# Hand-ordered first projection group with split x/weight loads, constant loads moved to the sync queue and later ticks, and a reordered three-product matmul helper for plain groups

A Trainium2 kernel in Tile, reviewed for correctness before it was run.

## The reference

~~~python
import math
import jax, jax.numpy as jnp
from jax import lax
import numpy as np
D_MODEL = 2048
BATCH = 1
SEQ = 256
DEPTH = 2
N_MIXERS = 2
N_HEADS = 8
HEAD_DIM_QK = 128
HEAD_DIM_V = 256
Q_BLOCK = 128
D_RNN = D_MODEL
N_RNN_BLOCKS = 8
RNN_BLOCK = D_RNN // N_RNN_BLOCKS
CONV_WIDTH = 4
RG_C = 8.0
D_FF = 4 * D_MODEL
D_PLE = 256
N_ATTN = (DEPTH + 1) // 2
N_REC = DEPTH // 2
EPS = 1e-6
kernel_name = 'hybrid_diffattn_rglru_sqrelu_ple'
def rmsnorm(x, g):
    xf = x.astype(jnp.float32)
    y = xf * lax.rsqrt(jnp.mean(xf * xf, axis=-1, keepdims=True) + EPS)
    return (y * g.astype(jnp.float32)).astype(x.dtype)
def lambda_init(layer_idx):
    return 0.8 - 0.6 * math.exp(-0.3 * layer_idx)
def diff_attention(xn, w_qkv, g_q, g_k, lam_q1, lam_k1, lam_q2, lam_k2, g_sub, w_o, lam0):
    B, S, _ = xn.shape
    nq = N_HEADS * 2 * HEAD_DIM_QK
    qkv = xn @ w_qkv
    q, k, v = jnp.split(qkv, [nq, 2 * nq], axis=-1)
    q = rmsnorm(q.reshape(B, S, N_HEADS, 2, HEAD_DIM_QK), g_q)
    k = rmsnorm(k.reshape(B, S, N_HEADS, 2, HEAD_DIM_QK), g_k)
    v = v.reshape(B, S, N_HEADS, HEAD_DIM_V)
    lam = (jnp.exp(jnp.sum(lam_q1.astype(jnp.float32) * lam_k1.astype(jnp.float32)))
           - jnp.exp(jnp.sum(lam_q2.astype(jnp.float32) * lam_k2.astype(jnp.float32)))
           + lam0)
    slopes = jnp.exp2(-8.0 * jnp.arange(1, N_HEADS + 1, dtype=jnp.float32) / N_HEADS)
    scale = HEAD_DIM_QK ** -0.5
    n_blk = S // Q_BLOCK
    qb = q.reshape(B, n_blk, Q_BLOCK, N_HEADS, 2, HEAD_DIM_QK).transpose(1, 0, 2, 3, 4, 5)
    k_pos = jnp.arange(S)
    def block(args):
        q_blk, start = args
        s = jnp.einsum('bqhcd,bkhcd->bhcqk', q_blk, k,
                       preferred_element_type=jnp.float32) * scale
        q_pos = start + jnp.arange(Q_BLOCK)
        dist = (q_pos[:, None] - k_pos[None, :]).astype(jnp.float32)
        s = s - slopes[None, :, None, None, None] * dist
        s = jnp.where(dist >= 0, s, -jnp.inf)
        pr = jax.nn.softmax(s, axis=-1)
        attn = pr[:, :, 0] - lam * pr[:, :, 1]
        return jnp.einsum('bhqk,bkhd->bqhd', attn, v,
                          preferred_element_type=jnp.float32)
    o = lax.map(block, (qb, jnp.arange(n_blk) * Q_BLOCK))
    o = o.transpose(1, 0, 2, 3, 4).reshape(B, S, N_HEADS, HEAD_DIM_V)
    o = rmsnorm(o, g_sub) * (1.0 - lam0)
    return o.reshape(B, S, N_HEADS * HEAD_DIM_V).astype(xn.dtype) @ w_o
def rglru_block(xn, w_in, conv_w, conv_b, w_ga, b_ga, w_gx, b_gx, lam, w_o):
    B, S, _ = xn.shape
    u = xn @ w_in
    gate, xr = jnp.split(u, 2, axis=-1)
    y = jax.nn.gelu(gate, approximate=True)
    xc = lax.conv_general_dilated(
        xr, conv_w[:, None, :].astype(xr.dtype), window_strides=(1,),
        padding=[(CONV_WIDTH - 1, 0)], dimension_numbers=('NWC', 'WIO', 'NWC'),
        feature_group_count=D_RNN) + conv_b
    xb = xc.reshape(B, S, N_RNN_BLOCKS, RNN_BLOCK)
    r = jax.nn.sigmoid((jnp.einsum('bsni,nij->bsnj', xb, w_ga).reshape(B, S, D_RNN)
                        + b_ga).astype(jnp.float32))
    ig = jax.nn.sigmoid((jnp.einsum('bsni,nij->bsnj', xb, w_gx).reshape(B, S, D_RNN)
                         + b_gx).astype(jnp.float32))
    log_a = -RG_C * r * jax.nn.softplus(-lam.astype(jnp.float32))
    a = jnp.exp(log_a)
    b = jnp.sqrt(-jnp.expm1(2.0 * log_a)) * (ig * xc.astype(jnp.float32))
    def combine(left, right):
        a1, b1 = left
        a2, b2 = right
        return a1 * a2, a2 * b1 + b2
    _, h = lax.associative_scan(combine, (a, b), axis=1)
    return (h.astype(xn.dtype) * y) @ w_o
def sqrelu_mlp(xn, w_up, w_down):
    return jnp.square(jax.nn.relu(xn @ w_up)) @ w_down
def setup_inputs(seed: int = 0) -> dict:
    key = jax.random.key(seed)
    ks = jax.random.split(key, 32)
    f32 = jnp.float32
    D, H, DK, DV = D_MODEL, N_HEADS, HEAD_DIM_QK, HEAD_DIM_V
    def nrm(k, shape, scale):
        return jax.random.normal(k, shape, f32) * scale
    def gain(k, shape):
        return 1.0 + 0.05 * jax.random.normal(k, shape, f32)
    a_c = jax.random.uniform(ks[20], (N_REC, D_RNN), f32, 0.9, 0.999)
    s = a_c ** (1.0 / RG_C)
    lam_rec = jnp.log(s) - jnp.log1p(-s)
    return {
        'x': jax.random.normal(ks[0], (BATCH, SEQ, D), f32),
        'p': jax.random.normal(ks[1], (DEPTH, BATCH, SEQ, D_PLE), f32),
        'g_mix': gain(ks[2], (DEPTH, D)),
        'g_mlp': gain(ks[3], (DEPTH, D)),
        'g_ple': gain(ks[4], (DEPTH, D)),
        'w_qkv': nrm(ks[5], (N_ATTN, D, 4 * H * DK + H * DV), D ** -0.5),
        'g_q': gain(ks[6], (N_ATTN, DK)),
        'g_k': gain(ks[7], (N_ATTN, DK)),
        'lam_q1': nrm(ks[8], (N_ATTN, DK), 0.1),
        'lam_k1': nrm(ks[9], (N_ATTN, DK), 0.1),
        'lam_q2': nrm(ks[10], (N_ATTN, DK), 0.1),
        'lam_k2': nrm(ks[11], (N_ATTN, DK), 0.1),
        'g_sub': gain(ks[12], (N_ATTN, DV)),
        'w_o_attn': nrm(ks[13], (N_ATTN, H * DV, D), (H * DV) ** -0.5),
        'w_in_rec': nrm(ks[14], (N_REC, D, 2 * D_RNN), D ** -0.5),
        'conv_w': nrm(ks[15], (N_REC, CONV_WIDTH, D_RNN), CONV_WIDTH ** -0.5),
        'conv_b': nrm(ks[16], (N_REC, D_RNN), 0.01),
        'w_gate_a': nrm(ks[17], (N_REC, N_RNN_BLOCKS, RNN_BLOCK, RNN_BLOCK), RNN_BLOCK ** -0.5),
        'b_gate_a': nrm(ks[18], (N_REC, D_RNN), 0.01),
        'w_gate_x': nrm(ks[19], (N_REC, N_RNN_BLOCKS, RNN_BLOCK, RNN_BLOCK), RNN_BLOCK ** -0.5),
        'b_gate_x': nrm(ks[21], (N_REC, D_RNN), 0.01),
        'lam_rec': lam_rec,
        'w_o_rec': nrm(ks[22], (N_REC, D_RNN, D), D_RNN ** -0.5),
        'w_up': nrm(ks[23], (DEPTH, D, D_FF), D ** -0.5),
        'w_down': nrm(ks[24], (DEPTH, D_FF, D), D_FF ** -0.5),
        'w_ple_proj': nrm(ks[25], (DEPTH, D_PLE, D), D_PLE ** -0.5),
        'w_ple_gate': nrm(ks[26], (DEPTH, D, D), D ** -0.5),
    }
def reference(x, p, g_mix, g_mlp, g_ple, w_qkv, g_q, g_k, lam_q1, lam_k1, lam_q2,
              lam_k2, g_sub, w_o_attn, w_in_rec, conv_w, conv_b, w_gate_a, b_gate_a,
              w_gate_x, b_gate_x, lam_rec, w_o_rec, w_up, w_down, w_ple_proj,
              w_ple_gate):
    h = x
    for i in range(DEPTH):
        xn = rmsnorm(h, g_mix[i])
        j = i // N_MIXERS
        if i % N_MIXERS == 0:
            mix = diff_attention(xn, w_qkv[j], g_q[j], g_k[j], lam_q1[j], lam_k1[j],
                                 lam_q2[j], lam_k2[j], g_sub[j], w_o_attn[j],
                                 lambda_init(i))
        else:
            mix = rglru_block(xn, w_in_rec[j], conv_w[j], conv_b[j], w_gate_a[j],
                              b_gate_a[j], w_gate_x[j], b_gate_x[j], lam_rec[j],
                              w_o_rec[j])
        h = h + mix
        h = h + sqrelu_mlp(rmsnorm(h, g_mlp[i]), w_up[i], w_down[i])
        ple_gate = jax.nn.sigmoid(rmsnorm(h, g_ple[i]) @ w_ple_gate[i])
        h = h + ple_gate * (p[i] @ w_ple_proj[i])
    return h
_drawn_inputs = setup_inputs
def setup_inputs(seed=0):
    import zlib
    import numpy as np
    out = dict(_drawn_inputs(seed))
    spreads = {}
    factors = {'g_ple': 7.817, 'conv_b': 4.552, 'b_gate_a': 64.0, 'b_gate_x': 30.094}
    for name, (base, spread) in spreads.items():
        noise = np.random.default_rng([zlib.crc32(name.encode()), seed]).standard_normal(out[name].shape)
        drawn = base * np.exp(spread * noise) if base else spread * noise
        out[name] = __import__('jax').numpy.asarray(drawn.astype(out[name].dtype))
    for name, factor in factors.items():
        out[name] = (out[name] * factor).astype(out[name].dtype)
    return out
~~~

## The kernel before

This version passed the check below.

Parts that the change does not touch are left out, as marked.

~~~python
import math
from contextlib import ExitStack
import concourse.bass as bass
import concourse.tile as tile
from concourse import mybir
from concourse.masks import make_identity
from concourse._compat import with_exitstack
F32 = mybir.dt.float32
F32R = mybir.dt.float32r
AF = mybir.ActivationFunctionType
ALU = mybir.AluOpType
AX = mybir.AxisListType
ENG = mybir.EngineType
PSUM = bass.MemoryType.PSUM
P = 128
D = 2048
SEQ = 256
NT = SEQ // P
NH = 8
DK = 128
DV = 256
DFF = 4 * D
DPLE = 256
NB = 512
EPS = 1e-6
KT_D = D // P
KC = 4
SK = 2
W_RAW = 3
W_SPLIT = 4
GW_AT = 2
GELU_C = math.sqrt(2.0 / math.pi)
NEG = -3.0e38
def lambda_init(i):
    return 0.8 - 0.6 * math.exp(-0.3 * i)
class Chunk:
    ring = 0
    def __init__(self, src, nk):
        self.nk, self.raw, self.pre = nk, None, None
        self.pieces = [(lambda raw: raw[:, :nk], src)]
class Sub:
    own, blocks, form = None, None, None
    def __init__(self, chunk, k0):
        self.chunk, self.k0, self.hi, self.lo = chunk, k0, None, None
class Group:
    def __init__(self, w, k0, nk, n0, lhs, evict, flip=False):
        self.lhs, self.evict, self.nk, self.flip, self.subs, self.pre = lhs, evict, nk, flip, [], {}
        for c in range(0, nk, KC):
            n = min(KC, nk - c)
            r0 = (k0 + c) * P
            src = w[r0 : r0 + n * P, n0 : n0 + NB].rearrange("(c p) n -> p c n", p=P)
            ch = Chunk(src, n)
            self.subs += [Sub(ch, s) for s in range(0, n, SK)]
S3, S1, S2, S4, X11, X12, X22, X21 = range(8)
FORMS = (
# ... lines 56 to 58 left out
SUMS = {"U1": ("W11", "W12"), "T2": ("U1", "W22"), "T4": ("T2", "W21"), "T3": ("W12", "W22")}
BT = 4
class Batch:
    def __init__(self, seven, hi, lo):
        self.seven, self.hi, self.lo = seven, hi, lo
    def lhs(self, kt, t):
        return self.form(kt // 2, ((X11, X12), (X21, X22))[t][kt % 2])
    def form(self, j, f):
        f -= 0 if self.seven else X11
        return self.hi[:, j, f], self.lo[:, j, f]
class Blocks:
    def __init__(self, w, b, n0):
        r0 = b * BT * P
        rows = w[r0 : r0 + BT * P].rearrange("(c p) n -> p c n", p=P)
        self.chunks = [Chunk(rows[:, :, n0 + i * NB : n0 + (i + 1) * NB], BT) for i in range(2)]
        for c in self.chunks:
            c.ring = 1
        self.sums = {}
    def of(self, name):
        if name in self.sums:
            return self.sums[name]
        return self.chunks[int(name[2]) - 1].raw[:, int(name[1]) - 1 :: 2]
class SevenGroup:
    flip = False
    def __init__(self, w, batches, n0, hid, middle, evict):
        self.hid, self.middle, self.evict, self.subs, self.pre = hid, middle, evict, [], {}
        self.what = []
        for b, seven in batches:
            bl = Blocks(w, b, n0)
            if seven:
                for i, (form, _, _) in enumerate(FORMS):
                    s = Sub(bl.chunks[0 if form in ("W11", "W21") else 1], 0)
                    s.blocks, s.form = bl, i
                    self.subs.append(s)
                    self.what.append((b, i, None))
            else:
                for n in range(2):
                    for j in range(BT // SK):
                        self.subs.append(Sub(bl.chunks[n], j * SK))
                        self.what.append((b, None, (n, j)))
        self.first, self.last = {}, {}
        for i, (_, form, nj) in enumerate(self.what):
            for k in [FORMS[form][2]] if nj is None else self.plain(nj[0]):
                self.first.setdefault(k, i)
                self.last[k] = i
        self.mid = max(self.last[k] for k in ("P1", "P5", "P6", "P7"))
    @staticmethod
    def plain(n):
        return (("P2", "P4"), ("P3", "Z"))[n]
    def products(self, i, s):
        b, form, nj = self.what[i]
        x, out = self.hid[b], []
        if nj is None:
            _, f, k = FORMS[form]
            for j in range(2):
                out.append((k,) + x.form(j, f) + (s.hi[:, j], s.lo[:, j]))
        else:
            n, j = nj
            for t in range(NT):
                for kk in range(SK):
                    out.append((self.plain(n)[t],) + x.lhs(2 * j + kk, t) + (s.hi[:, kk], s.lo[:, kk]))
        res = []
        for n, o in enumerate(out):
            k = o[0]
            same = [m for m, q in enumerate(out) if q[0] == k]
            res.append(o + (self.first[k] == i and n == same[0], self.last[k] == i and n == same[-1]))
        return res
@with_exitstack
def trunk_kernel(ctx: ExitStack, tc, a, out):
    nc = tc.nc
    cp = ctx.enter_context(tc.tile_pool(name="cp", bufs=1))
    wraw = ctx.enter_context(tc.tile_pool(name="wraw", bufs=W_RAW))
    wsp = ctx.enter_context(tc.tile_pool(name="wsp", bufs=W_SPLIT))
    xp = ctx.enter_context(tc.tile_pool(name="xp", bufs=2))
    wk = ctx.enter_context(tc.tile_pool(name="wk", bufs=2))
    def t4(shape, dtype=F32):
        return wk.tile(shape, dtype, tag="t4", name="t4", bufs=3)
    def v4(shape, dtype=F32):
        return wk.tile(shape, dtype, tag="v4", name="v4", bufs=2)
    def t2(shape, dtype=F32):
        return wk.tile(shape, dtype, tag="t2", name="t2", bufs=3)
    def t1(shape, dtype=F32):
        return wk.tile(shape, dtype, tag="t1", name="t1", bufs=3)
    def big(shape, dtype=F32):
        return wk.tile(shape, dtype, tag="big", name="big", bufs=4)
    sm = ctx.enter_context(tc.tile_pool(name="sm", bufs=4))
    ps_acc = ctx.enter_context(tc.tile_pool(name="ps_acc", bufs=6, space=PSUM))
    ps_tp = ctx.enter_context(tc.tile_pool(name="ps_tp", bufs=2, space=PSUM))
    def psum(shape):
        return ps_acc.tile(shape, F32, tag="acc", name="acc")
    x = a["x"][0]
    p = a["p"]
    o_v = out[0].rearrange("(t p) d -> p t d", p=P)
    state = {"tick": 0}
    pending = []
    def defer(delay, fn):
        pending.append((state["tick"] + delay, len(pending), fn))
    def run_due(everything=False):
        while True:
            due = [e for e in pending if everything or e[0] <= state["tick"]]
            if not due:
                return
            for e in due:
                pending.remove(e)
                e[2]()
    h = cp.tile([P, NT, D], F32, name="h")
    x_v = x.rearrange("(t p) d -> p t d", p=P)
    def load_x(c0, n):
        nc.sync.dma_start(h[:, :, c0 : c0 + n], x_v[:, :, c0 : c0 + n])
    ident = cp.tile([P, P], F32, name="ident")
    make_identity(nc, ident)
    mhalf = cp.tile([P, 8], F32, name="mhalf")
    nc.gpsimd.memset(mhalf, -0.5)
    rows_g = t1([P, P])
    rows_a = t1([P, P])
    rows_b = t1([P, P])
    def vec_rows(v):
        return v.rearrange("l (c q) -> (l c) q", q=P)
    def load_rows(rows, names, queue=nc.gpsimd):
        at = 0
        for nm in names:
            v = vec_rows(a[nm]) if nm != "conv_w" else vec_rows(a[nm][0])
            queue.dma_start(rows[at : at + v.shape[0]], v)
            at += v.shape[0]
        return at
    def columns(rows, cols):
        n = cols.shape[1]
        tp = ps_tp.tile([P, NB], F32, name="tp")
        nc.tensor.transpose(tp[:, :n], rows[:n], ident[:n, :n])
        nc.vector.tensor_copy(cols, tp[:, :n])
    G_MIX, G_MLP, G_PLE = 0, 32, 64
    ng, na, nv = 32, 68, 128
    cols_g = cp.tile([P, ng], F32, name="cols_g")
    cols_a = cp.tile([P, na], F32, name="cols_a")
    cols_b = cp.tile([P, nv], F32, name="cols_b")
    load_rows(rows_g, ("g_mix",), nc.scalar)
    warm = sm.tile([P, 8], F32, name="warm", bufs=1)
    def gain(i):
        return cols_g[:, i : i + 1] if i < ng else cols_a[:, i - ng : i - ng + 1]
    g_sub = cols_a[:, 66:68]
    conv_w = cols_b[:, 0:64]
    conv_b = cols_b[:, 64:80]
    b_ga = cols_b[:, 80:96]
    b_gx = cols_b[:, 96:112]
    lam_r = cols_b[:, 112:128]
    LAM0 = lambda_init(0)
    gqs = cp.tile([P, 1], F32, name="gqs")
    gks = cols_a[:, 65:66]
    gss = cp.tile([P, 2], F32, name="gss")
    neg_lam = cp.tile([P, 1], F32, name="neg_lam")
    mtab = cp.tile([P, NT, SEQ], F32, name="mtab")
    def const_loads():
        load_rows(rows_a, ("g_mlp", "g_ple", "g_q", "g_k", "g_sub"))
        load_rows(rows_b, ("conv_w", "conv_b", "b_gate_a", "b_gate_x", "lam_rec"))
    def const_columns():
        columns(rows_a, cols_a)
        columns(rows_b, cols_b)
        nc.vector.tensor_scalar_mul(gqs, cols_a[:, 64:65], DK**-0.5)
        nc.vector.tensor_scalar_mul(gss, g_sub, 1.0 - LAM0)
    def lam_setup():
        lamv = t2([P, 4, DK])
        for i, nm in enumerate(("lam_q1", "lam_k1", "lam_q2", "lam_k2")):
            nc.gpsimd.dma_start(lamv[:, i], a[nm][0].partition_broadcast(P))
        def finish():
            lamm = t1([P, 2, DK])
            nc.vector.tensor_tensor(lamm, lamv[:, 0::2], lamv[:, 1::2], op=ALU.mult)
            lams = sm.tile([P, 2], F32, name="lams", bufs=1)
            nc.vector.tensor_reduce(lams, lamm, axis=AX.X, op=ALU.add)
            lame = sm.tile([P, 2], F32, name="lame", bufs=1)
            nc.scalar.activation(lame, lams, AF.Exp)
            nc.vector.tensor_tensor(neg_lam, lame[:, 1:2], lame[:, 0:1], op=ALU.subtract)
            nc.vector.tensor_scalar(neg_lam, neg_lam, LAM0, None, op0=ALU.subtract)
        defer(4, finish)
    def mask_setup():
        nc.gpsimd.iota(
            mtab, pattern=[[-P, NT], [1, SEQ]], base=0, channel_multiplier=-1, allow_small_or_imprecise_dtypes=True
        )
        nc.gpsimd.affine_select(
            mtab, mtab, pattern=[[P, NT], [-1, SEQ]], compare_op=ALU.is_ge, fill=NEG, base=0, channel_multiplier=1
        )
    sp8 = cp.tile([P, 16], F32, name="sp8")
    nsp8 = cp.tile([P, 16], F32, name="nsp8")
    def softplus_setup():
        def t(nm):
            return sm.tile([P, 16], F32, name=nm, bufs=1)
# ... lines 244 to 258 left out
        nc.vector.tensor_scalar_mul(nsp8, ser, -8.0)
    def mm3(ps, lh, ll, rh, rl, start, stop):
        nc.tensor.matmul(ps, lhsT=lh, rhs=rh, start=start, stop=False)
        nc.tensor.matmul(ps, lhsT=lh, rhs=rl, start=False, stop=False)
        nc.tensor.matmul(ps, lhsT=ll, rhs=rh, start=False, stop=stop)
    def split(hi, lo, src):
        nc.scalar.copy(hi, src)
        nc.vector.tensor_tensor(lo, src, hi.bitcast(F32), op=ALU.subtract)
    def split_scaled(hi, lo, src, scale):
        nc.scalar.activation(hi, src, AF.Copy, scale=scale)
        nc.vector.scalar_tensor_tensor(lo, in0=src, scalar=scale, in1=hi.bitcast(F32), op0=ALU.mult, op1=ALU.subtract)
    def rstd(ss, n, width, name):
        m = sm.tile([P, n], F32, name=name + "_m")
        nc.gpsimd.tensor_scalar(m, ss, 1.0 / width, EPS, op0=ALU.mult, op1=ALU.add)
        r = sm.tile([P, n], F32, name=name + "_r")
        nc.gpsimd.tensor_tensor(r, m, mhalf[:, :n], op=ALU.pow)
        return r
    def x32(shape):
        return xp.tile(shape, F32R, tag="x32", name="x32")
    class Operand:
        def __init__(self, hi, lo):
            self.hi, self.lo = hi, lo
        def lhs(self, kt, t):
            return self.hi[:, kt, t * P : (t + 1) * P], self.lo[:, kt, t * P : (t + 1) * P]
    class Wide(Operand):
        def __init__(self):
            self.both = x32([P, KT_D, 2, SEQ])
            self.hi, self.lo = self.both[:, :, 0], self.both[:, :, 1]
    class Norm(Wide):
        def __init__(self, gcol):
            super().__init__()
            self.g = gcol
            self.ss = sm.tile([P, NT, D // NB], F32, name="n_ss", bufs=2)
            self.r = self.r2 = None
        def stat(self, nb):
            for t in range(NT):
# ... lines 295 to 298 left out
            if nb == D // NB - 1:
                tot = sm.tile([P, NT], F32, name="n_tot", bufs=2)
                nc.vector.tensor_reduce(tot, self.ss, axis=AX.X, op=ALU.add)
                self.r = rstd(tot, NT, D, "n")
                self.r2 = sm.tile([P, NT], F32, name="n_r2", bufs=2)
                nc.gpsimd.tensor_tensor(self.r2, self.r, self.r, op=ALU.mult)
        def transpose(self, nb, b):
            tp = ps_tp.tile([P, 2, SEQ], F32, name="tp")
            k0 = nb * 4 + b * 2
            for i in range(2):
                for t in range(NT):
                    nc.tensor.transpose(
                        tp[:, i, t * P : (t + 1) * P], h[:, t, (k0 + i) * P : (k0 + i + 1) * P], ident
                    )
            for i in range(2):
                split_scaled(self.hi[:, k0 + i], self.lo[:, k0 + i], tp[:, i], gain(self.g + k0 + i))
        def rt(self, t):
            return self.r[:, t : t + 1]
        def feed(self, nb):
            self.stat(nb)
            for b in range(2):
                defer(1 + b, lambda b=b: self.transpose(nb, b))
    def stream(groups):
        subs = [s for g in groups for s in g.subs]
        chunks = []
        for s in subs:
            if not any(c is s.chunk for c in chunks[-2:]):
                chunks.append(s.chunk)
        cidx = {id(c): i for i, c in enumerate(chunks)}
        done = {"load": 0, "split": 0}
        turn = {"raw": 0, "split": 0}
        def load_to(i):
            while done["load"] < min(i + 1, len(chunks)):
                c = chunks[done["load"]]
                turn["raw"] += c.ring
                if c.ring and turn["raw"] % (W_RAW + 1) == 0:
                    c.raw = big([P, KC, NB])
                else:
                    c.raw = wraw.tile([P, KC, NB], F32, name="w_raw")
                if c.pre is not None:
                    c.pre()
                for dst, src in c.pieces:
                    if callable(src):
                        src()
                    else:
                        nc.sync.dma_start(dst(c.raw), src)
                done["load"] += 1
        def split_form(s):
            bl = s.blocks
            src = bl.of(FORMS[s.form][0])
            nc.scalar.copy(s.hi, src)
            after = FORMS[s.form + 1][0] if s.form + 1 < len(FORMS) else None
            if after in SUMS:
                load_to(cidx[id(bl.chunks[1])])
                one, two = (bl.of(nm) for nm in SUMS[after])
                bl.sums[after] = t4([P, SK, NB])
                nc.vector.tensor_tensor(bl.sums[after], one, two, op=ALU.add)
            nc.vector.tensor_tensor(s.lo, src, s.hi.bitcast(F32), op=ALU.subtract)
        def split_to(i):
            while done["split"] < min(i + 1, len(subs)):
                s = subs[done["split"]]
                load_to(cidx[id(s.chunk)])
                if s.own is not None:
                    s.own(s)
                else:
                    turn["split"] += s.chunk.ring
                    at = turn["split"] % (W_SPLIT + 2) if s.chunk.ring else 2
                    if at == 0:
                        s.hi, s.lo = (v4([P, SK, NB], F32R) for _ in range(2))
                    elif at == 1:
                        both = big([P, 2, SK, NB], F32R)
                        s.hi, s.lo = both[:, 0], both[:, 1]
                    else:
                        s.hi = wsp.tile([P, SK, NB], F32R, name="w_hi")
                        s.lo = wsp.tile([P, SK, NB], F32R, name="w_lo")
                    if s.blocks is None:
                        split(s.hi, s.lo, s.chunk.raw[:, s.k0 : s.k0 + SK])
                    else:
                        split_form(s)
                done["split"] += 1
        j = 0
        for g in groups:
            seven = isinstance(g, SevenGroup)
            if seven:
                acc = {}
            else:
                acc = [psum([P, NB]) for _ in range(4 if g.flip else NT)]
            kt = 0
            for i, s in enumerate(g.subs):
                load_to(cidx[id(s.chunk)] + W_RAW - 1)
                if i in g.pre:
                    g.pre[i](split_to)
                split_to(j + W_SPLIT - 1)
                j += 1
                if s.own is not None:
                    continue
                if seven:
                    prods = g.products(i, s)
                    for q in prods:
                        if q[0] not in acc:
                            acc[q[0]] = ps_tp.tile([P, NB], F32, name="tp") if q[0] in ("P3", "Z") else psum([P, NB])
                    for k, lh, ll, rh, rl, first, last in prods:
                        nc.tensor.matmul(acc[k], lhsT=lh, rhs=rh, start=first, stop=False)
                        nc.tensor.matmul(acc[k], lhsT=ll, rhs=rh, start=False, stop=False)
                    for k, lh, ll, rh, rl, first, last in prods:
                        nc.tensor.matmul(acc[k], lhsT=lh, rhs=rl, start=False, stop=last)
                    if i == g.mid:
                        g.middle(acc)
                elif g.flip:
                    x = g.lhs()
                    for f in range(4):
                        fs = slice(f * P, (f + 1) * P)
                        for kk in range(SK):
                            k = kt + kk
                            parts = [
                                (acc[f][:, :SEQ], s.lo[:, kk, fs], x.hi[:, k]),
                                (acc[f], s.hi[:, kk, fs], x.both[:, k].rearrange("p a t -> p (a t)")),
                            ]
                            if k == 0:
                                parts.reverse()
                            for n, (o, lh, rh) in enumerate(parts):
                                nc.tensor.matmul(
                                    o, lhsT=lh, rhs=rh, start=k == 0 and n == 0, stop=k == g.nk - 1 and n == 1
                                )
                else:
                    for t in range(NT):
                        for kk in range(SK):
                            k = kt + kk
                            lh, ll = g.lhs(k, t)
                            mm3(acc[t], lh, ll, s.hi[:, kk], s.lo[:, kk], k == 0, k == g.nk - 1)
                kt += SK
                state["tick"] += 1
                run_due()
            g.evict(acc)
        run_due(everything=True)
    groups = []
    pT = {}
    def p_setup(l):
        p_sb = t2([P, NT, DPLE])
        nc.gpsimd.dma_start(p_sb, p[l, 0].rearrange("(t q) d -> q t d", q=P))
        pT[l] = Operand(*(wk.tile([P, 2, SEQ], F32R, name="pT" + c, bufs=1) for c in "hl"))
        def transpose():
            tp = ps_tp.tile([P, 2, SEQ], F32, name="tp")
            for k in range(2):
                for t in range(NT):
                    nc.tensor.transpose(tp[:, k, t * P : (t + 1) * P], p_sb[:, t, k * P : (k + 1) * P], ident)
            split(pT[l].hi, pT[l].lo, tp)
        defer(4, transpose)
    n0 = Norm(G_MIX)
    attnT = [[big([P, 4, 3, P], F32R) for _ in range(2)] for _ in range(2)]
    qk = {}
    def qk_evict(which, hp):
        def evict(acc):
            qn = t4([P, NT, NB])
            for t in range(NT):
                nc.scalar.activation(qn[:, t], acc[t], AF.Copy, scale=n0.rt(t))
            ss = sm.tile([P, NT * 4], F32, name="q_ss")
            for t in range(NT):
                sq = t2([P, 4, DK])
                nc.scalar.activation(sq, acc[t], AF.Square, scale=n0.rt(t))
                nc.vector.tensor_reduce(ss[:, t * 4 : t * 4 + 4], sq, axis=AX.X, op=ALU.add)
            r = rstd(ss, NT * 4, DK, "q")
            def normalize():
                q8 = qn.rearrange("p t (g d) -> p (t g) d", d=DK)
                nc.vector.tensor_tensor(q8, q8, r.unsqueeze(2).broadcast_to([P, NT * 4, DK]), op=ALU.mult)
            defer(1, normalize)
            w = 0 if which == "q" else 2
            def transpose(b):
                if "t" not in qk:
                    qk["t"] = x32([P, 2, 4, 4, SEQ])
                hl = qk["t"][:, hp % 2, :, 2 * b : 2 * b + 2]
                tp = ps_tp.tile([P, 2, SEQ], F32, name="tp")
                for i in range(2):
                    g = 2 * b + i
                    for t in range(NT):
                        nc.tensor.transpose(tp[:, i, t * P : (t + 1) * P], qn[:, t, g * DK : (g + 1) * DK], ident)
                split_scaled(hl[:, w], hl[:, w + 1], tp, gqs if which == "q" else gks)
            for b in range(2):
                defer(3 + b, lambda b=b: transpose(b))
            if which == "k":
                defer(5, lambda: scores(hp))
        return evict
    def softmax(ps, heads, t, nk):
        n = len(heads)
        s = t2([P, n, 2, nk])
        for i, hd in enumerate(heads):
            nc.vector.scalar_tensor_tensor(
                s[:, i],
                in0=mtab[:, t, :nk].unsqueeze(1).broadcast_to([P, 2, nk]),
                scalar=2.0 ** -(hd + 1),
                in1=ps[:, i],
# ... lines 490 to 493 left out
        nm = sm.tile([P, 2 * n], F32, name="nm")
        nc.vector.tensor_reduce(nm, s2, axis=AX.X, op=ALU.max)
        nc.vector.tensor_scalar_mul(nm, nm, -1.0)
        z = sm.tile([P, n, 2], F32, name="z")
# ... lines 498 to 501 left out
        nc.vector.tensor_scalar_mul(z[:, :, 1], z[:, :, 1], neg_lam)
        at = t1([P, n, nk])
        for i in range(n):
            nc.vector.tensor_scalar_mul(s[:, i, 1], s[:, i, 1], z[:, i, 1:2])
# ... lines 506 to 509 left out
    def scores(hp):
        qkv = qk["t"][:, hp % 2]
        q, k = Operand(qkv[:, 0], qkv[:, 1]), Operand(qkv[:, 2], qkv[:, 3])
        heads = (2 * hp, 2 * hp + 1)
        at0, at1 = [], [None, None]
        def dot(ps, g, t, nk):
            ts = slice(t * P, (t + 1) * P)
            mm3(ps, q.hi[:, g, ts], q.lo[:, g, ts], k.hi[:, g, :nk], k.lo[:, g, :nk], True, True)
        def late(i):
            ps = psum([P, 1, 2, SEQ])
# ... lines 520 to 528 left out
        def transpose(i):
            tp = ps_tp.tile([P, 4, P], F32, name="tp")
            nc.tensor.transpose(tp[:, 0], at0[0][:, i], ident)
            nc.tensor.transpose(tp[:, 1], at1[i][:, 0, :P], ident)
            nc.tensor.transpose(tp[:, 2], at1[i][:, 0, P:], ident)
            hd = heads[i]
            split(attnT[hd // 4][0][:, hd % 4], attnT[hd // 4][1][:, hd % 4], tp[:, :3])
        early()
        defer(1, lambda: late(0))
        defer(2, lambda: late(1))
        defer(4, lambda: transpose(0))
        defer(5, lambda: transpose(1))
    def v_evict(hp):
        def evict(acc):
            vh = v4([P, NT, NB], F32R)
            vl = v4([P, NT, NB], F32R)
            for t in range(NT):
                split_scaled(vh[:, t], vl[:, t], acc[t], n0.rt(t))
            on = t4([P, NT, 2, DV])
            def pv(t):
                ps = psum([P, 2, DV])
                for i in range(2):
                    hd = 2 * hp + i
                    blocks = [(0, 0)] if t == 0 else [(1, 0), (2, 1)]
                    for n, (b, kt) in enumerate(blocks):
                        vs = slice(i * DV, (i + 1) * DV)
                        ah, al = (at[:, hd % 4, b] for at in attnT[hd // 4])
                        mm3(ps[:, i], ah, al, vh[:, kt, vs], vl[:, kt, vs], n == 0, n == len(blocks) - 1)
                ss = sm.tile([P, 2], F32, name="o_ss")
                for i in range(2):
# ... lines 559 to 561 left out
                def scale():
                    for i in range(2):
                        nc.vector.tensor_scalar_mul(on[:, t, i], ps[:, i], r[:, i : i + 1])
                defer(1, scale)
            def transpose(i):
                tp = ps_tp.tile([P, 2, SEQ], F32, name="tp")
                for hf in range(2):
                    for t in range(NT):
                        nc.tensor.transpose(
                            tp[:, hf, t * P : (t + 1) * P], on[:, t, i, hf * P : (hf + 1) * P], ident
                        )
# ... lines 573 to 580 left out
    def add_to_h(acc, nb, scale):
        for t in range(NT):
# ... lines 583 to 585 left out
            else:
                nc.vector.scalar_tensor_tensor(
                    hb, in0=acc[t], scalar=scale()[:, t : t + 1], in1=hb, op0=ALU.mult, op1=ALU.add
                )
    def residual_evict(nb, norm, scale=None):
        def evict(acc):
            add_to_h(acc, nb, scale)
            if norm is not None:
# ... lines 594 to 612 left out
    NBT = DFF // (BT * P)
    SLOTS = 4
    def is_seven(b):
        return b % 2 == 0
    def mlp(l, norm_in, norm_out):
# ... lines 618 to 626 left out
        def up_evict(b):
            def evict(acc):
                hid[b] = bt = batch(b)
                fs = []
# ... lines 631 to 662 left out
        def down(half, bs):
# ... lines 664 to 666 left out
            def middle(acc):
# ... lines 668 to 672 left out
                for k, o in (("M", "M"), ("N", "B")):
                    nc.vector.scalar_tensor_tensor(
                        keep[k], in0=acc["P5"], scalar=-1.0, in1=keep[o], op0=ALU.mult, op1=ALU.subtract
                    )
            def evict(acc):
                r2 = norm_in().r2
                for t, n, ps, other in ((0, 0, "P2", "P1"), (1, 0, "P4", "B"), (0, 1, "P3", "M"), (1, 1, "Z", "N")):
# ... lines 680 to 693 left out
    def ple(l, norm_in, norm_out):
        pps, sgs = {}, {}
        def pp_evict(nb):
            def evict(acc):
                pps[nb] = v4([P, NT, NB])
                for t in range(NT):
# ... lines 700 to 703 left out
        def gate_evict(nb):
            def evict(acc):
                sgs[nb] = t4([P, NT, NB])
                for t in range(NT):
# ... lines 708 to 746 left out
    def xr_evict(nb):
        half = nb // 2
        def evict(acc):
# ... lines 750 to 758 left out
            def conv(b):
                cs = slice(2 * b, 2 * b + 2)
                tp = ps_tp.tile([P, 2, SEQ], F32, name="tp")
                for i in range(2):
                    for t in range(NT):
                        c0 = (2 * b + i) * P
                        nc.tensor.transpose(tp[:, i, t * P : (t + 1) * P], xr[:, t, c0 : c0 + P], ident)
                nc.scalar.copy(xt[:, cs, 3:], tp)
                for i in range(2):
# ... lines 768 to 778 left out
            def gates(c):
# ... lines 780 to 785 left out
                for g in range(2):
                    for k in range(2):
                        e = n * 4 + g * 2 + k
                        mm3(ps[:, g], gh[:, e, js], gl[:, e, js], xch[:, 2 * n + k], xcl[:, 2 * n + k], k == 0, k == 1)
                r, th, hx = rg["r"][:, cc], rg["th"][:, cc], rg["h"][half][:, cc]
                nc.scalar.activation(r, ps[:, 0], AF.Sigmoid, bias=b_ga[:, ct : ct + 1])
# ... lines 792 to 795 left out
            for b in range(2):
                defer(1 + b, lambda b=b: conv(b))
            for c in range(4):
                defer(4 + c, lambda c=c: gates(c))
            if nb % 2 == 1:
                for n, fn in enumerate(recur(half)):
                    defer(9 + n, fn)
        return evict
    def recur(half):
        def decay(q):
# ... lines 806 to 834 left out
    def gelu_evict(nb):
        def evict(acc):
            y = t4([P, NT, NB])
            for t in range(NT):
                rt = n_mix1().rt(t)
                g = t2([P, NB])
                nc.scalar.activation(g, acc[t], AF.Copy, scale=rt)
                z = t2([P, NB])
                nc.scalar.activation(z, acc[t], AF.Square, scale=rt)
                nc.scalar.activation(z, z, AF.Copy, scale=0.044715, bias=1.0)
                nc.vector.tensor_tensor(z, z, g, op=ALU.mult)
                nc.scalar.activation(z, z, AF.Tanh, scale=GELU_C)
                nc.vector.scalar_tensor_tensor(y[:, t], in0=z, scalar=1.0, in1=g, op0=ALU.add, op1=ALU.mult)
            def transpose(b):
                tp = ps_tp.tile([P, 2, SEQ], F32, name="tp")
                for i in range(2):
                    for t in range(NT):
                        c0 = (2 * b + i) * P
                        nc.tensor.transpose(tp[:, i, t * P : (t + 1) * P], y[:, t, c0 : c0 + P], ident)
                ks = slice(nb * 4 + 2 * b, nb * 4 + 2 * b + 2)
                hk = rg["h"][nb // 2][:, (nb % 2) * 4 + 2 * b : (nb % 2) * 4 + 2 * b + 2]
                hy = t2([P, 2, SEQ])
                nc.vector.scalar_tensor_tensor(hy, in0=tp, scalar=0.5, in1=hk, op0=ALU.mult, op1=ALU.mult)
                split(yT().hi[:, ks], yT().lo[:, ks], hy)
            for b in range(2):
                defer((4 if nb % 2 else 6) + b, lambda b=b: transpose(b))
        return evict
    def gate_chunk(nb):
        ch = Chunk(None, KC)
        v = lambda raw: raw.rearrange("p k n -> p (k n)").rearrange("p (n g k j) -> p n g k j", n=2, g=2, k=2)
        ch.pieces = [
            (
                lambda raw, n=n, g=g: v(raw)[:, n, g],
                a[nm][0, 2 * nb + n].rearrange("(k q) j -> q k j", q=P),
            )
            for g, nm in enumerate(("w_gate_a", "w_gate_x"))
            for n in range(2)
        ]
        subs = [Sub(ch, k) for k in range(0, KC, SK)]
        def own(s):
            es = slice(2 * s.k0, 2 * s.k0 + 4)
            gh, gl = gate_weights()
            split(gh[:, es], gl[:, es], s.chunk.raw[:, s.k0 : s.k0 + SK].rearrange("p k (e j) -> p (k e) j", e=2))
        for s in subs:
            s.own = own
        return subs
    rec = [Group(w_in, 0, KT_D, D + nb * NB, lambda kt, t: n_mix1().lhs(kt, t), xr_evict(nb)) for nb in range(4)]
    rec += [Group(w_in, 0, KT_D, nb * NB, lambda kt, t: n_mix1().lhs(kt, t), gelu_evict(nb)) for nb in range(4)]
    rec = [rec[i] for i in (0, 1, 4, 2, 5, 3, 6, 7)]
    for nb, at in enumerate((1, 2, 4, 6)):
        g = rec[at]
        s0, s1 = gate_chunk(nb)
        g.subs = g.subs[:GW_AT] + [s0] + g.subs[GW_AT : GW_AT + 2] + [s1] + g.subs[GW_AT + 2 :]
    groups.extend(rec)
    n_mlp1 = later(lambda: Norm(G_MLP + 16))
    for nb in range(4):
        groups.append(Group(a["w_o_rec"][0], 0, KT_D, nb * NB, lambda kt, t: yT().lhs(kt, t), residual_evict(nb, n_mlp1)))
    n_ple1 = later(lambda: Norm(G_PLE + 16))
    mlp(1, n_mlp1, n_ple1)
    ple(1, n_ple1, None)
    first = groups[0]
    chunks = [first.subs[i].chunk for i in range(0, len(first.subs), KC // SK)]
    w0 = w_qkv[: KC * P, :NB].rearrange("(c p) n -> p c n", p=P)
    chunks[0].pieces = []
    for k in range(0, KC, SK):
        chunks[0].pieces += [
            (None, lambda k=k: load_x(k * P, SK * P)),
            (lambda raw, k=k: raw[:, k : k + SK], w0[:, k : k + SK]),
        ]
    for i in range(1, 4):
        chunks[i].pre = lambda i=i: load_x(i * NB, NB)
    def feed_x(i):
        n0.transpose(i // 2, i % 2)
        if i % 2 == 1:
            n0.stat(i // 2)
    first.pre = {i: (lambda _, i=i: feed_x(i + 1)) for i in range(7)}
    def begin(split_to):
        with tc.manual_schedule(engines={ENG.DVE, ENG.Activation, ENG.PE}):
            nc.scalar.activation(warm, mhalf, AF.Copy)
            columns(rows_g, cols_g)
            for i in range(2):
                feed_x(i)
                split_to(i)
    first.pre[0] = begin
    defer(1, const_loads)
    defer(3, mask_setup)
    defer(5, const_columns)
    defer(9, lam_setup)
    defer(12, softplus_setup)
    defer(40, lambda: p_setup(0))
    stream(groups)
_INS = [
    "x", "p", "g_mix", "g_mlp", "g_ple", "w_qkv", "g_q", "g_k", "lam_q1", "lam_k1", "lam_q2", "lam_k2", "g_sub",
    "w_o_attn", "w_in_rec", "conv_w", "conv_b", "w_gate_a", "b_gate_a", "w_gate_x", "b_gate_x", "lam_rec", "w_o_rec",
    "w_up", "w_down", "w_ple_proj", "w_ple_gate",
]
_OUTS = [((1, SEQ, D), "float32")]
def kernel(**inputs):
    import numpy as _np
    import concourse.bacc as _bacc
    import concourse.tile as _tile
    from concourse import mybir as _mybir
    from concourse.bass_utils import run_bass_kernel_spmd as _run
    nc = _bacc.Bacc("TRN2", target_bir_lowering=False, num_devices=1)
    arrays, args = {}, {}
    for name in _INS:
        v = _np.ascontiguousarray(inputs[name])
        arrays[f"in_{name}_dram"] = v
        args[name] = nc.dram_tensor(f"in_{name}_dram", v.shape, _mybir.dt.from_np(v.dtype), kind="ExternalInput").ap()
    shape, dtype = _OUTS[0]
    out = nc.dram_tensor("out_0_dram", shape, _mybir.dt.from_np(_np.dtype(dtype)), kind="ExternalOutput").ap()
    with _tile.TileContext(nc) as tc:
        trunk_kernel(tc, args, out)
    r = _run(nc, [arrays], core_ids=[0])
    return r.results[0]["out_0_dram"]
~~~

## The change

The opening of the kernel is latency-bound, so the whole first q projection group is now emitted in a fixed order on PE, ACT and DVE. Each step transposes the next slice of x, multiplies the current one and splits the next weights. Every chunk of the first group loads x and weights in alternating 256-row pieces, so work can start as soon as a piece lands. Constant loads, the mask and the constant transposes are moved to other ticks around this. A shared helper `plain` reorders the three split products so the two products using `s.hi` come before those using `s.lo`, and on the last step it finishes `acc[0]` before `acc[1]`.

~~~diff
--- before.py
+++ after.py
@@ -173,9 +173,9 @@
     rows_a = t1([P, P])
     rows_b = t1([P, P])
     def vec_rows(v):
         return v.rearrange("l (c q) -> (l c) q", q=P)
-    def load_rows(rows, names, queue=nc.gpsimd):
+    def load_rows(rows, names, queue=nc.sync):
         at = 0
         for nm in names:
             v = vec_rows(a[nm]) if nm != "conv_w" else vec_rows(a[nm][0])
             queue.dma_start(rows[at : at + v.shape[0]], v)
@@ -375,16 +375,49 @@
                         split(s.hi, s.lo, s.chunk.raw[:, s.k0 : s.k0 + SK])
                     else:
                         split_form(s)
                 done["split"] += 1
+        def plain(g, acc, s, kt):
+            last = kt + SK == g.nk
+            both = [(t, kk) for t in range(NT) for kk in range(SK)]
+            for ts in [(0,), (1,)] if last else [(0, 1)]:
+                here = [e for e in both if e[0] in ts]
+                for t, kk in here:
+                    lh, ll = g.lhs(kt + kk, t)
+                    nc.tensor.matmul(acc[t], lhsT=lh, rhs=s.hi[:, kk], start=kt + kk == 0, stop=False)
+                    nc.tensor.matmul(acc[t], lhsT=ll, rhs=s.hi[:, kk], start=False, stop=False)
+                for t, kk in here:
+                    lh, _ = g.lhs(kt + kk, t)
+                    nc.tensor.matmul(acc[t], lhsT=lh, rhs=s.lo[:, kk], start=False, stop=last and kk == SK - 1)
+        def opening(g, acc):
+            n = len(g.subs)
+            load_to(W_RAW - 1)
+            with tc.manual_schedule(engines={ENG.DVE, ENG.Activation, ENG.PE}):
+                g.begin()
+                split_to(0)
+                for i, s in enumerate(g.subs):
+                    load_to(cidx[id(s.chunk)] + W_RAW - 1)
+                    if i + 1 < n:
+                        g.feed(i + 1)
+                    plain(g, acc, s, i * SK)
+                    split_to(i + 1 + int(i == n - 2) + 2 * int(i == n - 1))
+                    if i + 1 < n:
+                        g.stats(i + 1)
+                    state["tick"] += 1
+                    run_due()
         j = 0
         for g in groups:
             seven = isinstance(g, SevenGroup)
             if seven:
                 acc = {}
             else:
                 acc = [psum([P, NB]) for _ in range(4 if g.flip else NT)]
             kt = 0
+            if g is groups[0]:
+                opening(g, acc)
+                j = len(g.subs)
+                g.evict(acc)
+                continue
             for i, s in enumerate(g.subs):
                 load_to(cidx[id(s.chunk)] + W_RAW - 1)
                 if i in g.pre:
                     g.pre[i](split_to)
@@ -420,13 +453,9 @@
                                 nc.tensor.matmul(
                                     o, lhsT=lh, rhs=rh, start=k == 0 and n == 0, stop=k == g.nk - 1 and n == 1
                                 )
                 else:
-                    for t in range(NT):
-                        for kk in range(SK):
-                            k = kt + kk
-                            lh, ll = g.lhs(k, t)
-                            mm3(acc[t], lh, ll, s.hi[:, kk], s.lo[:, kk], k == 0, k == g.nk - 1)
+                    plain(g, acc, s, kt)
                 kt += SK
                 state["tick"] += 1
                 run_due()
             g.evict(acc)
@@ -893,33 +922,26 @@
     mlp(1, n_mlp1, n_ple1)
     ple(1, n_ple1, None)
     first = groups[0]
     chunks = [first.subs[i].chunk for i in range(0, len(first.subs), KC // SK)]
-    w0 = w_qkv[: KC * P, :NB].rearrange("(c p) n -> p c n", p=P)
-    chunks[0].pieces = []
-    for k in range(0, KC, SK):
-        chunks[0].pieces += [
-            (None, lambda k=k: load_x(k * P, SK * P)),
-            (lambda raw, k=k: raw[:, k : k + SK], w0[:, k : k + SK]),
-        ]
-    for i in range(1, 4):
-        chunks[i].pre = lambda i=i: load_x(i * NB, NB)
-    def feed_x(i):
-        n0.transpose(i // 2, i % 2)
-        if i % 2 == 1:
-            n0.stat(i // 2)
-    first.pre = {i: (lambda _, i=i: feed_x(i + 1)) for i in range(7)}
-    def begin(split_to):
-        with tc.manual_schedule(engines={ENG.DVE, ENG.Activation, ENG.PE}):
-            nc.scalar.activation(warm, mhalf, AF.Copy)
-            columns(rows_g, cols_g)
-            for i in range(2):
-                feed_x(i)
-                split_to(i)
-    first.pre[0] = begin
-    defer(1, const_loads)
-    defer(3, mask_setup)
-    defer(5, const_columns)
+    for i, c in enumerate(chunks):
+        src = w_qkv[i * KC * P : (i + 1) * KC * P, :NB].rearrange("(c p) n -> p c n", p=P)
+        c.pieces = []
+        for k in range(0, KC, SK):
+            c.pieces += [
+                (None, lambda k=i * KC + k: load_x(k * P, SK * P)),
+                (lambda raw, k=k: raw[:, k : k + SK], src[:, k : k + SK]),
+            ]
+    def begin():
+        nc.scalar.activation(warm, mhalf, AF.Copy)
+        columns(rows_g, cols_g)
+        first.feed(0)
+    first.begin = begin
+    first.feed = lambda i: n0.transpose(i // 2, i % 2)
+    first.stats = lambda i: n0.stat(i // 2) if i % 2 == 1 else None
+    defer(1, mask_setup)
+    defer(5, const_loads)
+    defer(10, const_columns)
     defer(9, lam_setup)
     defer(12, softplus_setup)
     defer(40, lambda: p_setup(0))
     stream(groups)
~~~

## The check

The check is the build for the chip, then a run in the instruction-level simulator with its race detector on. The run must end, and the outputs must be finite and agree with the reference within bounds. The ways it can end:

A. it passes
B. a data race: two accesses to the same memory (SBUF, PSUM or DRAM) that nothing orders, a PSUM bank conflict among them
C. a semaphore race: a wait that different increments can meet, or an increment or clear that is not ordered with a wait and can change what the wait sees
D. deadlock or hang: instructions wait on each other for ever, whether the build finds the cycle, the simulator stops, or the run times out
E. NaN or inf turns up in an output or on the way
F. wrong values: finite, but they differ from the reference by more than the check allows
G. a read of memory that was never written or still holds another tile's data, or an access out of bounds
H. the build refuses the kernel: no space, an operand or instruction that the hardware rules do not allow, or a check of the builder such as low-precision accumulation
I. the chip stops the program with an error

## The review, before the run

**Order inside `opening` (highest risk).** PE, ACT and DVE now run in code order over eight steps, so a slot that an instruction on one of them needs and that only a later instruction on the same engine frees would deadlock.

- `w_raw` has 3 slots. `load_to(W_RAW - 1)` takes chunks 0–2.
  - Chunk 3 is requested at i=2 and needs chunk 0 (subs 0 and 1), which is split by the end of i=0.
  - Chunk 4 at i=4 needs subs 2 and 3, split by the end of i=2.
  - Chunk 5 at i=6 needs subs 4 and 5, split by the end of i=4.
- `w_hi`/`w_lo` have 4 slots each. `split_to(i + 1 + int(i == n - 2) + 2 * int(i == n - 1))` gives 1,2,3,4,5,6,8,10.
  - Sub 8 reuses sub 4's slot at i=6, and subs 9 and 10 reuse those of 5 and 6 at i=7.
  - The matmuls of subs 4, 5 and 6 are already emitted in each case.
- Group 1 starts with `j = len(g.subs)` = 8. It asks for chunk 6 (chunk 3 is split) and sub 11 (sub 7 is consumed).
- `tp` has 2 slots. The transpose for step i+1 waits for the evacuation of step i-1, which is earlier in ACT and DVE order.

**Operands present before use.** `begin` feeds slice 0. Step i calls `g.feed(i + 1)` before `plain`, and slice i covers k-tiles 2i and 2i+1, exactly what `plain(g, acc, s, i * SK)` reads. `load_x` uses `k=i * KC + k` bound as a default, and `src[:, k : k + SK]` is evaluated immediately, so there is no late binding. The pieces cover all 16 k-tiles of x and of the weights. `stats` runs at 1, 3, 5 and 7, so all four `ss` columns exist and `n0.r` is set at i=6, before `g.evict(acc)`.

**Constants.** `const_loads` is emitted at tick 5, `const_columns` at tick 10.
- The first consumer of `gqs` is the q transpose: evict at tick 8, plus `defer(3 + b…)`, gives tick 11.
- `softplus_setup` (tick 12) reads `lam_r`, also after 10.
- `gks` and `neg_lam` are needed only after the next group.
- The row counts still match: 32+32+1+1+2 = 68 and 64+16·4 = 128, so the transposes read only written rows.
- `rows_g`, `rows_a` and `rows_b` fill the three `t1` slots. `lamm` (tick 13) takes one already released.
- Moving the loads to `nc.sync` makes them plain hardware-generated copies without cast. They wait on no later PE work.

**PSUM accumulation in `plain`.** `acc[0]` and `acc[1]` are open together. The Trainium skill's "PSUM — Partial Sum Buffer" page says a starting matmul clears the written-bits of its whole bank in the quadrants it writes. Each `psum([P, NB])` is 128×512 fp32, one bank, so neither start disturbs the other.
- `start` is true only for the first product of k=0 for each t.
- `stop` falls on the last `s.lo` product of each t.
- The three products hi·hi, lo·hi and hi·lo appear once per (t, kk), as in `mm3`.
- With nk=2 (the PLE projection) the only step is also the last: each t starts and stops once.
- Groups with `own` subs skip before `kt += SK`, so `last` stays correct.

**Cross-engine ordering.** Tile still generates the semaphores. ACT and DVE reading the same `tp` bank in `split_scaled` is unchanged. GpSimd work inside the block (`mask_setup`, `rstd`) reads SBUF only, and no instruction in the block on the listed engines consumes its results.

**Numerics.** Only the order of fp32 additions changes. Shapes, dtypes and SBUF size are unchanged.

**Least trusted place.** The long `tc.manual_schedule` block now encloses sync DMAs that need slot releases, and GpSimd work. The earlier block was short, though it already recycled `tp` slots. The counts above show every wait pointing backwards in code order, so no cycle appears.

Chances: A 0.87, B 0.02, C 0.01, D 0.05, E 0.005, F 0.015, G 0.01, H 0.015, I 0.005.

Forecast: A

## The result

The version passed the check. It also gave the right result on a Trainium2 chip.

## An earlier try

An earlier version of this change produced NaN or inf:

~~~text
NonfiniteError: tp_115 has 32768 nan elements, 100%
~~~

From that version to this one:

~~~diff
--- before.py
+++ after.py
@@ -384,18 +384,19 @@
                 for t, kk in here:
                     lh, ll = g.lhs(kt + kk, t)
                     nc.tensor.matmul(acc[t], lhsT=lh, rhs=s.hi[:, kk], start=kt + kk == 0, stop=False)
                     nc.tensor.matmul(acc[t], lhsT=ll, rhs=s.hi[:, kk], start=False, stop=False)
                 for t, kk in here:
                     lh, _ = g.lhs(kt + kk, t)
                     nc.tensor.matmul(acc[t], lhsT=lh, rhs=s.lo[:, kk], start=False, stop=last and kk == SK - 1)
         def opening(g, acc):
             n = len(g.subs)
+            load_to(W_RAW - 1)
             with tc.manual_schedule(engines={ENG.DVE, ENG.Activation, ENG.PE}):
                 g.begin()
                 split_to(0)
                 for i, s in enumerate(g.subs):
                     load_to(cidx[id(s.chunk)] + W_RAW - 1)
                     if i + 1 < n:
                         g.feed(i + 1)
                     plain(g, acc, s, i * SK)
                     split_to(i + 1 + int(i == n - 2) + 2 * int(i == n - 1))
~~~

## Which parts matter

Each of these was run through the same check:

- the change without its part at lines 177 to 177 (from `def load_rows(rows, names, queue=nc.gpsimd):`) of the kernel before: passed the check

## Why

**Loads before the first transpose.** This decides the case. `g.begin()` calls `first.feed(0)`, which transposes `h[:, t, (k0 + i) * P : (k0 + i + 1) * P]` for the first 256 columns. Those columns are written by `load_x`, which runs only when `load_to` walks the chunk pieces. Tile derives a read-after-write dependency from what was emitted earlier, so the load must come before the transpose in code.

In the passing version `load_to(W_RAW - 1)` stands ahead of the block and emits chunks 0 to 2. The earlier try lacked that one line. Its first `load_x` came from `split_to(0)`, after `g.begin()`, so the first transposes read `h` before any write to it had been emitted. The later load could only be ordered behind that read.

The tool text fits this. "tp_115 has 32768 nan elements, 100%" is the size of one `tp[:, i]` of 128 × 256, the operand of `split_scaled`. The number 115 is not tied here to a particular tile. The line was the whole difference between the two versions.

**Later slices.** Step i runs `load_to(cidx[id(s.chunk)] + W_RAW - 1)` before `g.feed(i + 1)`.
- Slice i+1 belongs to chunk (i+1)//2, and by then chunks up to i//2 + 2 have been emitted.
- A chunk carries both of its 256-column x pieces, through `load_x(k * P, SK * P)` with `k=i * KC + k`. These match the transpose's `k0 = nb * 4 + b * 2`.

**Slots under the fixed order.**
- Chunk 3 is requested at i=2, and chunk 0's two subs are split by the end of i=0. Chunks 4 and 5, at i=4 and i=6, find chunks 1 and 2 split.
- `split_to` reaches 1, 2, 3, 4, 5, 6, 8, 10. With four split slots, subs 8, 9 and 10 reuse those of subs 4, 5 and 6, whose matmuls are already emitted.
- Each of these slots is released by code that stands earlier, so they form no cycle. A larger lookahead was not run.

**Accumulation.** `plain` interleaves `acc[0]` and `acc[1]`, each a full 2 KiB bank. The Trainium skill's "PSUM — Partial Sum Buffer" page says a starting matmul clears the written-bits of its own bank only, so the two groups do not disturb each other.
- `start=kt + kk == 0` is true once per accumulator.
- On a chip, writing `kk == 0` there would restart the sum at every step and lose the earlier k-tiles (not run).
- Each pair (t, kk) still gets the three products of `mm3`; only the order of addition changes.

**Constants.** `const_loads` at tick 5 precedes `const_columns` at tick 10. The first use of `gqs` comes at tick 11: the evict at tick 8 plus `defer(3 + b, ...)`. Putting `const_columns` after that tick would make the transpose read an unwritten `gqs` (not run).

**The queue.** The change without its `load_rows` default, which keeps the loads on gpsimd, also passed. Correctness does not depend on moving them to sync.

**Not settled.** No run isolates the new order in `plain`, the tick changes or the extra lookahead. Whether the change made the kernel faster is not shown.

## On a chip

The version also gave the right result on a Trainium2 chip, so little stays open beyond other inputs and repeated runs, of which nothing is shown. The NaN that exposed the earlier try comes from the simulator's fill of unwritten memory; what a chip would have read from `h` there rests on nothing shown.

## The review in hindsight

The forecast was right, and the slot counts, the split lookahead, the ticks and the start and stop flags hold as written.

There is one real gap. Under "Operands present before use" the review says "`begin` feeds slice 0" and then checks that each slice is transposed before `plain` reads it, that the pieces are bound and cover all k-tiles, and that `stats` runs in time. It does not ask what puts `load_x` for slice 0 ahead of that transpose. The line that does so, `load_to(W_RAW - 1)`, appears only in the slot count, as "takes chunks 0–2".

The same paragraph would have read equally well for the earlier try, which failed exactly there. Following `h` from its writer in `load_to` to its first reader in `begin` would have shown that this one line carries the case.

The review named the long manual block as the least trusted place, and put the risk there in slot waits. The failure seen, in the earlier try, was a missing earlier write instead.

## What to carry to other kernels

When loads are issued lazily by a helper, check that the first reader in code order comes after the call that emits the write; Tile derives no ordering of a read behind a write that is emitted later. A prefetch call that looks like a performance matter may be the only thing that makes the first operand valid. When an opening or prologue is restructured, trace each buffer from its first writer to its first reader, as well as counting slots.
